# A change to a kernel

A Trainium2 kernel in raw Bass. Each change is traced through the code before it is run; then its result is given, and at the end why.

## The inputs

From the reference program:

~~~python
D_MODEL = 1024
BATCH = 1
SEQ = 256
DEPTH = 2
CTX_LEN = 256
GRID_W = 64
D_MIX = D_MODEL
DIFF_HEADS = 4
DIFF_HEAD_DIM = 32
DIFF_V_DIM = 2 * DIFF_HEAD_DIM
DIFF_WIDTH = DIFF_HEADS * DIFF_V_DIM
HGRN_HEADS = 4
HGRN_K = 128
HGRN_V = 128
HGRN_WIDTH = HGRN_HEADS * HGRN_V
HGRN_CHUNK = 32
SWA_Q_HEADS = 4
SWA_KV_HEADS = 2
SWA_GROUP = SWA_Q_HEADS // SWA_KV_HEADS
SWA_HEAD_DIM = 64
SWA_WIDTH = SWA_Q_HEADS * SWA_HEAD_DIM
WINDOW = 128
Q_BLOCK = 128
D_FF = 2816
N_EXPERTS = 8
TOP_K = 2
ROPE_BASE = 10000.0
NORM_EPS = 1e-6
IN_SIZES = (DIFF_WIDTH,) * 3 + (HGRN_WIDTH,) * 5 + (SWA_WIDTH, SWA_KV_HEADS * SWA_HEAD_DIM, SWA_KV_HEADS * SWA_HEAD_DIM)
D_IN = sum(IN_SIZES)
N_DENSE = (DEPTH + 1) // 2
N_MOE = DEPTH // 2
F32 = jnp.float32
kernel_name = 'hymba_style_diffusion_hybrid_trunk'
_drawn_inputs = setup_inputs
def setup_inputs(seed: int = 0) -> dict:
    key = jax.random.key(seed)
    ks = jax.random.split(key, 24)
    nrm = lambda k, shape, s: jax.random.normal(k, shape, F32) * s
    gain = lambda k, shape: 1.0 + 0.02 * jax.random.normal(k, shape, F32)
    return {
        'x': nrm(ks[0], (BATCH, SEQ, D_MODEL), 1.0),
        'c': nrm(ks[1], (BATCH, D_MODEL), 1.0),
        'ctx': nrm(ks[2], (BATCH, CTX_LEN, D_MODEL), 1.0),
        'c_ctx': nrm(ks[3], (D_MODEL,), 1.0),
        'ada_w': nrm(ks[4], (DEPTH, D_MODEL, 6 * D_MODEL), 0.5 * D_MODEL ** -0.5),
        'ada_b': nrm(ks[5], (DEPTH, 6 * D_MODEL), 0.02),
        'norm_mix_g': gain(ks[6], (DEPTH, D_MODEL)),
        'norm_ffn_g': gain(ks[7], (DEPTH, D_MODEL)),
        'w_in': nrm(ks[8], (DEPTH, D_MODEL, D_IN), D_MODEL ** -0.5),
        'w_out': nrm(ks[9], (DEPTH, D_MIX, D_MODEL), D_MIX ** -0.5),
        'diff_qk_norm_g': gain(ks[10], (DEPTH, 2, DIFF_HEAD_DIM)),
        'diff_lambda': nrm(ks[11], (DEPTH, 4, DIFF_HEAD_DIM), 0.1),
        'diff_subln_g': gain(ks[12], (DEPTH, DIFF_V_DIM)),
        'hgrn_lb_logits': nrm(ks[13], (2, DEPTH, HGRN_WIDTH), 0.5),
        'hgrn_norm_g': gain(ks[14], (DEPTH, HGRN_V)),
        'swa_qk_norm_g': gain(ks[15], (DEPTH, 2, SWA_HEAD_DIM)),
        'swa_sink': nrm(ks[16], (DEPTH, SWA_Q_HEADS), 0.5),
        'ffn_w1': nrm(ks[17], (N_DENSE, D_MODEL, D_FF), D_MODEL ** -0.5),
        'ffn_w3': nrm(ks[18], (N_DENSE, D_MODEL, D_FF), D_MODEL ** -0.5),
        'ffn_w2': nrm(ks[19], (N_DENSE, D_FF, D_MODEL), D_FF ** -0.5),
        'moe_router': nrm(ks[20], (N_MOE, D_MODEL, N_EXPERTS), D_MODEL ** -0.5),
        'moe_w1': nrm(ks[21], (N_MOE, N_EXPERTS, D_MODEL, D_FF), D_MODEL ** -0.5),
        'moe_w3': nrm(ks[22], (N_MOE, N_EXPERTS, D_MODEL, D_FF), D_MODEL ** -0.5),
        'moe_w2': nrm(ks[23], (N_MOE, N_EXPERTS, D_FF, D_MODEL), D_FF ** -0.5),
    }
def setup_inputs(seed=0):
    import zlib
    import numpy as np
    out = dict(_drawn_inputs(seed))
    spreads = {}
    factors = {'norm_mix_g': 6.389,
     'norm_ffn_g': 3.872,
     'diff_qk_norm_g': 8.0,
     'diff_lambda': 2.712,
     'diff_subln_g': 50.52,
     'hgrn_lb_logits': 8.0,
     'hgrn_norm_g': 6.904,
     'swa_qk_norm_g': 8.0,
     'swa_sink': 8.0}
    for name, (base, spread) in spreads.items():
        noise = np.random.default_rng([zlib.crc32(name.encode()), seed]).standard_normal(out[name].shape)
        drawn = base * np.exp(spread * noise) if base else spread * noise
        out[name] = jnp.asarray(drawn.astype(out[name].dtype))
    for name, factor in factors.items():
        out[name] = (out[name] * factor).astype(out[name].dtype)
    return out
~~~

## The kernel

This version passes the check below. Parts that the changes do not touch are left out, as marked.

~~~python
from contextlib import ExitStack
import math
import numpy as np
import concourse.bass as bass
import concourse.mybir as mybir
F32 = mybir.dt.float32
U8 = mybir.dt.uint8
BF16 = mybir.dt.bfloat16
I32 = mybir.dt.int32
ALU = mybir.AluOpType
ACT = mybir.ActivationFunctionType
AX = mybir.AxisListType
P = 128
D = 1024
KC = D // P
NT = 4
CTX_TILES, LAT_TILES = (0, 1), (2, 3)
DEPTH = 2
D_IN = 3840
D_FF = 2816
FC = D_FF // P
N_EXP = 8
# ... lines 23 to 50 left out
        for half, pos in enumerate((row, col)):
# ... lines 52 to 82 left out
def trunk(nc, t):
    ctx = ExitStack()
    with ctx:
# ... lines 86 to 88 left out
        def S(name):
            if name not in sems:
                sems[name] = ctx.enter_context(nc.semaphore(name))
            return sems[name]
        X = sb("X", [P, NT, D])
# ... lines 94 to 112 left out
        ROUT = sb("ROUT", [P, KC, N_EXP])
        NEGH = sb("NEGH", [P, 64])
        STAT = sb("STAT", [P, 3, 96])
        PS = ctx.enter_context(nc.psum_tensor("PS", [P, 8, 512], F32))
        def B(i):
            return PS[:, i, :]
        def kc(name, w=None):
            return K[:, K_AT[name]:K_AT[name] + (w or K_WIDTH[name])]
        ident = kc(K_ID)
        def A(at, *shape):
            n = int(np.prod(shape))
            a = int(at * 256)
            v = ARENA[:, a:a + n]
            names = "abcde"[:len(shape)]
            if len(shape) == 1:
                return v
            return v.rearrange(f"p ({' '.join(names)}) -> p {' '.join(names)}", **dict(zip(names[1:], shape[1:])))
# ... lines 130 to 133 left out
        FG = [A(56, NH, 512), A(64, NH, 512)]
        TB = [A(108, 1024), A(112, 1024)]
# ... lines 136 to 145 left out
        XN = A(24, NT, D)
        HT = A(0, KC, 512)
# ... lines 148 to 166 left out
            return v[:, 0], v[:, 1]
        ACTH, ACTL = parts(16, 44, FC, 512)
        HTH, HTL = parts(113, 16, KC, 512)
        MTH, MTL = parts(0, 16, KC, 512)
# ... lines 171 to 176 stand in the diff
            "qk_sq": 2, "qk_ss": 2, "qk_ms": 2, "qk_rstd": 2, "qk_x": 1 + NT, "qk_gained": 4, "qk_turned": 12,
            "qk_rotated": 4,
            "s_kt": 6, "s_kd": 6, "s_kv": 6, "s_st": 6 * NH, "s_o": NT, "s_ms": NT, "s_rstd": NT, "s_sq": NT * NH, "t_tp": 7,
            "t_act": 4, "t_dve": 3, "dp_x": NT, "o_gated": 2 * NT,
            "o_added": 2 * NT, "out_mm": 2 * NT}
# ... lines 182 to 187 left out
        def since(L, name):
            return L * in_layer0[name]
# ... lines 190 to 245 left out
        for L in range(DEPTH):
# ... lines 247 to 270 left out
            if L == 0:
                for key in FFN_LOADS:
# ... lines 273 to 276 left out
                    elif key[0] == "w2":
                        rows = min(4 * P, D_FF - 4 * P * n)
# ... lines 279 to 286 left out
        def raw_full(eng, key):
            it = items[key]
            eng.wait_ge(S(f"ring_full_{it['place']}"), it["full"])
            return it["raw"]
        def act_split(act, key):
# ... lines 292 to 294 left out
            act.activation(it["hi"], raw, ACT.Copy).then_inc(S("split_hi"), 1)
        def dve_split(dve, key):
            it = items[key]
            dve.wait_ge(S("split_hi"), it["number"])
            dve.tensor_tensor(it["lo"], it["raw"], it["hi"], ALU.subtract).then_inc(S("split_lo"), 1)
# ... lines 300 to 307 left out
        def stage_end(eng, me):
            eng.drain().then_inc(S(f"{me}_stage_done"), 1)
            stage_count[me] += 1
            for other in ENG:
                if other != me:
                    eng.wait_ge(S(f"{other}_stage_done"), stage_count[me])
# ... lines 314 to 327 left out
        for L in range(DEPTH):
# ... lines 329 to 353 left out
        def act_ada_row(act, L, i):
# ... lines 355 to 357 left out
            act.activation(MROW[L], B(ADA_ACC), ACT.Copy).then_inc(S("ada_row"), 1)
        def pe_ada_spread(pe, L, i, step):
# ... lines 360 to 368 left out
            else:
                rows = slice(32 * g, 32 * g + 2)
# ... lines 371 to 385 left out
        def dve_ada_gain(dve, L, m):
            g = {1: GMIX, 4: GFFN}[m]
            dve.wait_ge(S("ada_cp"), ada_first[L, 0 if m == 1 else 2] + 1)
            dve.scalar_tensor_tensor(out=MT[:, L, m, :, :], in0=MT[:, L, m, :, :], scalar=1.0, in1=bc(g[:, L, :], 2, 2),
                                     op0=ALU.add, op1=ALU.mult).then_inc(S("ada_gained"), 1)
        def norm_tiles(L, which):
            return list(range(NT)) if which == 0 else list(tiles(L))
        def act_squares(act, v):
            L, which = divmod(v, 2)
            tt = norm_tiles(L, which)
            for j, x in enumerate(tt):
                if v == 0 and x % 2 == 0:
                    act.wait_ge(S("ctx_loaded" if x == 0 else "x_loaded"), 16)
                if v == 2:
                    act.wait_ge(S("ffn_added"), 2 * x + 2)
                if which == 1:
# ... lines 402 to 407 stand in the diff
            n, tt, v = "norm_", norm_tiles(L, which), 2 * L + which
            if v == 0:
                act_setup(act)
# ... lines 411 to 414 left out
                act.wait_ge(S("ada_gained"), 1)
            if v == 1:
                act_split(act, SPLIT_ITEMS[0])
# ... lines 418 to 424 stand in the diff
            n, (L, which) = "norm_", divmod(v, 2)
            tt = norm_tiles(L, which)
            a, b = tt[0], tt[-1] + 1
# ... lines 428 to 430 left out
            pool.tensor_scalar(STAT[:, 1, a:b], STAT[:, 0, a:b], 1.0 / D, EPS, ALU.mult, ALU.add).then_inc(S(n + "ms"), 1)
            pool.wait_ge(S(n + "ms"), v + 1)
            pool.tensor_tensor(STAT[:, 2, a:b], STAT[:, 1, a:b], NEGH[:, 0:b - a], ALU.pow).then_inc(S(n + "rstd"), 1)
        def dve_norm(dve, L, which):
            n, tt, v = "norm_", norm_tiles(L, which), 2 * L + which
# ... lines 436 to 438 left out
            for x in tt:
                dve.tensor_scalar(XN[:, x, :], X[:, x, :], STAT[:, 2, x:x + 1], None, ALU.mult).then_inc(S(n + "xn"), 1)
# ... lines 441 to 443 left out
                dve.wait_ge(S("ada_gained"), 1)
            if v == 1:
                dve_split(dve, SPLIT_ITEMS[0])
# ... lines 447 to 453 stand in the diff
            n, tt, v = "norm_", norm_tiles(L, which), 2 * L + which
            nr = len({x // 2 for x in tt})
            pe.wait_ge(S(n + "xn"), 4 * v + len(tt))
            for k in range(KC):
                if v == 0 and k == 5:
                    pe_ada_mm(pe, 0, 3)
                    pe_ada_spread(pe, 0, 0, 0)
                ahead = 5 if v == 0 else 4
                if k >= ahead:
                    taken = k - ahead
                    pe.wait_ge(S(n + ("ht_act" if taken % 2 else "ht_dve")), 8 * v + nr * (taken // 2 + 1))
                for x in tt:
                    mm = pe.transpose(B(turn_bank(v, k))[:, P * x:P * x + P], XN[:, x, P * k:P * k + P], ident)
                mm.then_inc(S(n + "tp"), 1)
        FIRST = 6 * NT
        FILL_BANKS = (7, 6)
        def proj_places(L):
            seen = {"act": 0, "dve": 0}
            for n, (key, u, kind, c0, w, eng) in enumerate(proj_units(L)):
                i = seen[eng]
                seen[eng] += 1
                bank = FILL_BANKS[(n - FIRST) % 2] if n >= FIRST else i % 4 if eng == "act" else 4 + i % 3
                yield key, u, kind, w, eng, bank, i
# ... lines 477 to 485 left out
        def pe_proj_mm(pe, L, n, k):
            key, u, kind, w, eng, bank, i = list(proj_places(L))[n]
# ... lines 488 to 494 left out
        def pe_proj_first(pe, L):
            for n, (key, u, kind, w, eng, bank, i) in enumerate(list(proj_places(L))[:FIRST]):
# ... lines 497 to 502 left out
                if i >= banks:
                    pe.wait_ge(S(f"proj_{eng}"), since(L, f"proj_{eng}") + i - banks + 1)
                for k in range(KC):
                    if n == 0:
                        pe.wait_ge(S("norm_ht_act" if k % 2 else "norm_ht_dve"), 16 * L + 2 * (k // 2 + 1))
# ... lines 508 to 510 left out
        def pe_proj_fill(pe, L, step):
            j, k = divmod(step, KC)
            if k == 0:
                key, u, kind, w, eng, bank, i = list(proj_places(L))[FIRST + j]
# ... lines 515 to 521 left out
        def act_proj_one(act, L, n):
            key, u, kind, w, eng, bank, i = list(proj_places(L))[n]
# ... lines 524 to 527 left out
            elif key in ("bi", "bg"):
                act.activation((V if key == "bi" else G)[:, u, :], B(bank),
                               ACT.Copy if key == "bi" else ACT.Silu).then_inc(S("proj_act"), 1)
# ... lines 531 to 541 left out
        def dve_proj_one(dve, L, n):
            key, u, kind, w, eng, bank, i = list(proj_places(L))[n]
# ... lines 544 to 564 left out
        def dve_qk(dve, L):
# ... lines 566 to 572 left out
            dve.tensor_reduce(STAT[:, 0, 0:64], TMP.rearrange("p a (g d) -> p (a g) d", d=32), AX.X, ALU.add).then_inc(S(n + "ss"), 1)
            dve.tensor_reduce(STAT[:, 0, 64:88].rearrange("p (a g) -> p a g", g=6),
                              TMP2[:, :, 0:384].rearrange("p a (g d) -> p a g d", d=64), AX.X, ALU.add).then_inc(S(n + "ss"), 1)
# ... lines 576 to 589 left out
        def pool_qk(pool, L):
            n = "qk_"
            pool.wait_ge(S(n + "ss"), since(L, n + "ss") + 2)
            pool.tensor_scalar(STAT[:, 1, 0:64], STAT[:, 0, 0:64], 1.0 / 32, EPS, ALU.mult, ALU.add).then_inc(S(n + "ms"), 1)
            pool.tensor_scalar(STAT[:, 1, 64:88], STAT[:, 0, 64:88], 1.0 / 64, EPS, ALU.mult, ALU.add).then_inc(S(n + "ms"), 1)
# ... lines 595 to 598 left out
            for x in LAT_TILES:
                for src, dim, g, kcos, ksin in ((AQK[:, x, :], 32, 16, K_C32, K_S32),
# ... lines 601 to 616 left out
                    pool.tensor_tensor(src, TMP[:, x, 0:w], TMP2[:, x, 0:w], ALU.add).then_inc(S(n + "rotated"), 1)
# ... lines 618 to 632 left out
        def hgrn_double(eng, L, d, p, n_level):
            n, m, a = f"h{d}{p}_", LEVELS[n_level], first_query(L)
            def totals(level):
                flat = FG[d].rearrange("p a b -> p (a b)") if level % 2 == 0 else TB[d]
# ... lines 637 to 642 left out
            eng.wait_ge(S(f"h{p}_mm"), since(L, f"h{p}_mm") + n_level + 2)
            eng.wait_ge(S(n + "qp"), since(L, n + "qp") + 1)
            if n_level:
                eng.wait_ge(S(n + "upd"), since(L, n + "upd") + 3 * n_level)
            for g in range(2):
                qt = tv[:, g, a // (2 * m):, early]
                ins = eng.tensor_tensor(qv[:, g], qv[:, g], bc(qt, 2, m), ALU.mult)
            ins.then_inc(S(n + "upd"), 1)
            for g in range(2):
                ins = eng.tensor_tensor(kv[:, g], kv[:, g], bc(tv[:, g, :, late], 2, m), ALU.mult)
            ins.then_inc(S(n + "upd"), 1)
            new = totals(n_level + 1).rearrange("p (g b) -> p g b", g=2)
            eng.tensor_tensor(new, tv[:, :, :, 0], tv[:, :, :, 1], ALU.mult).then_inc(S(n + "upd"), 1)
# ... lines 656 to 660 left out
        def act_cross_keys(act, L, n_level, p):
# ... lines 662 to 664 left out
            for d in range(2):
# ... lines 666 to 669 left out
                act.activation(halves(KEX), halves(KE[d]), ACT.Copy).then_inc(S(f"h{p}_keys"), 1)
# ... lines 671 to 711 left out
        def dve_take(dve, L, p, n_level):
# ... lines 713 to 718 left out
            if n_level < 0:
                ins = dve.tensor_tensor(dst, src, bc(bc(ident, 1, nt), 1, 2), ALU.mult)
# ... lines 721 to 761 left out
        def pe_states(pe, L):
# ... lines 763 to 793 left out
        def act_states(act, L):
            n = "s_"
            rows, nt = out_rows(L)
            for i in range(3):
                for d in range(2):
# ... lines 799 to 801 left out
                    act.activation(KDT[:, d, :, :], B(4 * (i % 2) + d).rearrange("p (h k) -> p h k", k=P),
                                   ACT.Copy).then_inc(S(n + "kd"), 1)
# ... lines 804 to 808 left out
        def dve_states(dve, L):
            n = "s_"
            rows, nt = out_rows(L)
# ... lines 812 to 833 left out
        def pool_states(pool, L):
# ... lines 835 to 849 left out
        def dve_post(dve, L, step):
            n = "dp_"
            rows, nt = out_rows(L)
# ... lines 853 to 855 left out
            elif step == 1:
                dve.wait_ge(S(n + "sq"), L + 1)
                dve.tensor_reduce(STAT[:, 0, 0:NH * nt].rearrange("p (a g) -> p a g", g=NH),
                                  sq.rearrange("p a (g d) -> p a g d", d=64), AX.X, ALU.add).then_inc(S(n + "ss"), 1)
# ... lines 860 to 876 left out
        def pe_qkt(pe, L):
# ... lines 878 to 883 left out
            for b in range(7):
# ... lines 885 to 887 left out
                mm.then_inc(S(n + "tp"), 1)
        def act_qkt(act, L):
            for b in range(0, 7, 2):
                act.wait_ge(S("t_tp"), since(L, "t_tp") + b + 1)
                act.activation(QKT[:, b, :] if b < 4 else CT[:, b - 4, :], B(b), ACT.Copy).then_inc(S("t_act"), 1)
# ... lines 893 to 947 left out
        def act_att(act, L):
            n, us = "a_", units(L)
            act_proj_one(act, L, FIRST)
            for s in range(len(us) + 3):
# ... lines 952 to 970 left out
                if 2 <= s < len(us) + 2:
# ... lines 972 to 976 left out
                    act.activation(AT[:, u % 2, 0:nk], B(4)[:, 0:nk], ACT.Copy).then_inc(S(n + "at"), 1)
            act_proj_one(act, L, FIRST + NT - 1)
        def dve_att(dve, L):
            n, us = "a_", units(L)
            for s in range(len(us) + 4):
# ... lines 982 to 988 left out
                if s < len(us):
# ... lines 990 to 998 left out
                    else:
                        dve.tensor_reduce(AST[:, 0, s, 0:1], B(2 * (s % 2))[:, 0:nk], AX.X, ALU.max).then_inc(S(n + "mx"), 1)
# ... lines 1001 to 1003 left out
                if 1 <= s <= len(us):
# ... lines 1005 to 1008 left out
                    if kind == "D":
# ... lines 1010 to 1015 left out
                        dve.scalar_tensor_tensor(out=e, in0=EX[:, u % 4, 1, 0:nk], scalar=AST[:, 5, u, 0:1], in1=e,
                                                 op0=ALU.mult, op1=ALU.add).then_inc(S(n + "p"), 1)
                    else:
                        dve.tensor_tensor(AST[:, 5, u, 0:1], AST[:, 2, u, 0:1], AST[:, 3, u, 0:1], ALU.add).then_inc(S(n + "ratio"), 1)
# ... lines 1020 to 1028 left out
        def pe_out(pe, L):
            n, ts = "o_", list(tiles(L))
            for k in range(KC):
# ... lines 1032 to 1035 left out
                mm.then_inc(S(n + "tp"), 1)
            pe.wait_ge(S(n + "mt_lo"), KC * L + KC)
            for h in range(2):
                for half in range(2):
                    hi, lo = pe_parts(pe, ("out", L, h, half))
                    for i, x in enumerate(ts):
# ... lines 1042 to 1046 left out
                        if half == 1:
                            mm.then_inc(S("out_mm"), 1)
                    if half == 0:
                        mm.then_inc(S("out_half"), 1)
        def act_out(act, L):
# ... lines 1052 to 1054 left out
            for k in range(KC):
                act.wait_ge(S(n + "tp"), KC * L + k + 1)
                act.activation(MTH[:, k, a:], B(k % 4)[:, a:], ACT.Copy).then_inc(S(n + "mt_hi"), 1)
# ... lines 1058 to 1060 left out
        def dve_out(dve, L):
# ... lines 1062 to 1065 left out
            for k in range(KC):
                dve.wait_ge(S(n + "mt_hi"), KC * L + k + 1)
                dve.tensor_tensor(MTL[:, k, a:], B(k % 4)[:, a:], MTH[:, k, a:],
                                  ALU.subtract).then_inc(S(n + "mt_lo"), 1)
            for half in range(2):
                dve_split(dve, ("out", L, 1, half))
            for h in range(2):
                for j, x in enumerate(ts):
                    i = len(ts) * h + j
                    dve.wait_ge(S("out_mm"), since(L, "out_mm") + i + 1)
# ... lines 1076 to 1080 left out
                    dve.tensor_tensor(X[:, x, c], X[:, x, c], YT[:, i % 2, :], ALU.add).then_inc(S(n + "added"), 1)
# ... lines 1082 to 1142 left out
        def act_ffn(act):
            for k in range(KC):
                act.wait_ge(S("norm_ht_act" if k % 2 else "norm_ht_dve"), 8 + 2 * (k // 2 + 1))
                act.activation(HTH[:, k, :], HT[:, k, :], ACT.Copy).then_inc(S("in_hi"), 1)
            for key in SPLIT_ITEMS:
# ... lines 1148 to 1151 left out
                for c, chunk in enumerate(ffn_chunks(key)):
# ... lines 1153 to 1160 left out
                    else:
                        act.wait_ge(S("ffn_act"), i + 1)
                        act.activation(ACTH[:, i, :], UT[:, i % 4, :], ACT.Copy).then_inc(S("ffn_hi"), 1)
            act_squares(act, 2)
        def dve_ffn(dve):
            for k in range(KC):
                dve.wait_ge(S("in_hi"), k + 1)
                dve.tensor_tensor(HTL[:, k, :], HT[:, k, :], HTH[:, k, :], ALU.subtract).then_inc(S("in_lo"), 1)
            pending = []
            for key in SPLIT_ITEMS:
# ... lines 1171 to 1194 left out
                if key[0] == "w3":
                    for c in range(len(chunks)):
                        i = 4 * key[1] + c
                        dve.wait_ge(S("ffn_hi"), i + 1)
                        dve.tensor_tensor(ACTL[:, i, :], UT[:, i % 4, :], ACTH[:, i, :],
                                          ALU.subtract).then_inc(S("ffn_lo"), 1)
            for x in range(NT):
# ... lines 1202 to 1205 left out
                for h in range(2):
                    c = slice(512 * h, 512 * h + 512)
                    dve.wait_ge(S("ffn_gated"), 2 * x + h + 1)
                    dve.tensor_tensor(X[:, x, c], X[:, x, c], FTMP[:, 2 * x + h, :], ALU.add).then_inc(S("ffn_added"), 1)
        SLOTS = 96
        NPIECE, NSLOT = 24, 8
        HALF, HB = D_FF // 2, FC // 2
        RAW = [A(at, 3 * D) for at in (40, 52, 64, 76, 96, 108, 0, 12)]
        EARLY = 6
        WHI = [v.bitcast(BF16).rearrange("p (n two) -> p n two", two=2)[:, :, 1] for v in RAW]
        WLO = [A(at, 3 * D // 2).bitcast(BF16) for at in (24, 30, 88, 120, 126, 132, 138, 144)]
        UA = [A(150, HB * SLOTS), A(154.125, HB * SLOTS)]
        AEH = [v.bitcast(BF16).rearrange("p (n two) -> p n two", two=2)[:, :, 1] for v in UA]
        AEL = [A(158.25, HB * SLOTS // 2).bitcast(BF16), A(36, HB * SLOTS // 2).bitcast(BF16)]
        HEH, HEL = [A(at, KC * SLOTS // 2).bitcast(BF16).rearrange("p (k s) -> p k s", k=KC) for at in (38.0625, 94)]
        PG = [A(39.5625, SLOTS), A(95.5, SLOTS)]
        MOLD = BYTES
        PT = MOLD[:, 0:1024].bitcast(F32).rearrange("p (x s) -> p x s", x=2)
        PH = MOLD[:, 1024:1408].bitcast(BF16).rearrange("p (x s) -> p x s", x=2)
        XLP = GATE[:, 1, :, :].rearrange("p a n -> p (a n)").bitcast(BF16).rearrange("p (h x n) -> p h x n", h=2, x=2)
# ... lines 1226 to 1233 stand in the diff
        GT = MOLD[:, 1408:1408 + 8 * NIT].bitcast(F32).rearrange("p (x n) -> p x n", x=2)
# ... lines 1235 to 1266 stand in the diff
                then(dve.tensor_tensor(RT[:, 2, :, :], RT[:, 1, :, :], rev, ALU.mult))
                then(dve.tensor_reduce(RV[:, 2 + r, :], RT[:, 2, :, :], AX.X, ALU.max))
                then(dve.tensor_tensor(RT[:, 3 + r, :, :], RT[:, 2, :, :], bc(RV[:, 2 + r, :], 2, 8), ALU.is_equal))
                if r == 0:
                    then(dve.scalar_tensor_tensor(out=lg, in0=RT[:, 3, :, :], scalar=-3.0e38, in1=lg,
# ... lines 1272 to 1317 stand in the diff
                    body(c * N_EXP + e, e)
        def piece_words(q):
            return 2 * HALF if q < 16 else D * (YBLOCKS[q - 16][1] - YBLOCKS[q - 16][0])
        def sp_slot_free(sp, i, q):
            if q < 8:
                sp.wait_ge(S("m_used"), USED * i + 13 + q)
            elif q % 4 == 3:
# ... lines 1325 to 1332 stand in the diff
                half, k = q // 8, 2 * (q % 4)
                w = t["moe_w3" if q % 8 >= 4 else "moe_w1"][0, bass.ds(e, 1), P * k:P * k + 2 * P,
                                                           HALF * half:HALF * half + HALF]
                src = w.rearrange("a (k p) n -> p (a k) n", p=P)
                dst = RAW[q % NSLOT][:, 0:2 * HALF].rearrange("p (k n) -> p k n", k=2)
            else:
                c0, c1 = YBLOCKS[q - 16]
                w = t["moe_w2"][0, bass.ds(e, 1), P * c0:P * c1, :]
                src = w.rearrange("a (c p) n -> p (a c) n", p=P)
                dst = RAW[q % NSLOT][:, 0:D * (c1 - c0)].rearrange("p (c n) -> p c n", n=D)
            sp.dma_start(dst, src).then_inc(S(f"m_raw{q % NSLOT}"), 16)
        def sp_moe(sp):
# ... lines 1345 to 1351 stand in the diff
                    i, later = sp.snap(c * N_EXP + e), sp.snap(e + 1)
                    for q in range(NSLOT, NPIECE):
                        sp_piece(sp, i, e, q)
                    for q in range(NSLOT):
                        sp_piece(sp, i + 1, later, q)
                for q in range(NSLOT, NPIECE):
                    sp_piece(sp, c * N_EXP + N_EXP - 1, N_EXP - 1, q)
                for q in range(NSLOT):
                    sp_piece(sp, c * N_EXP + N_EXP, 0, q)
        def pe_gather(pe, i):
            pe.wait_ge(S("m_onehot"), 2 * i + 2)
            for k in range(KC):
                for n, (part, x) in enumerate(((XLH, 0), (XLH, 1), (XLL, 0), (XLL, 1))):
                    mm = pe.matmul(B(GBANK + k // 4)[:, SLOTS * (k % 4):SLOTS * (k % 4) + SLOTS],
                                   part[:, x, P * k:P * k + P], PH[:, x, :], start=n == 0, stop=n == 3)
                if k % 4 == 3:
                    mm.then_inc(S("m_gathered"), 1)
        def pe_scatter(pe, x):
# ... lines 1370 to 1382 stand in the diff
                hi, lo = WHI[q % NSLOT], WLO[q % NSLOT]
                for n in range(2):
                    k = 2 * (q % 4) + n
# ... lines 1386 to 1394 left out
                if q % 4 < 3:
                    mm.then_inc(S("m_used"), 1)
            def y_piece(i, q):
                pe.wait_ge(S("m_lo"), NPIECE * i + q + 1)
                hi, lo = WHI[q % NSLOT], WLO[q % NSLOT]
                c0, c1 = YBLOCKS[q - 16]
                for c in range(c0, c1):
                    if c in (0, HB):
                        pe.wait_ge(S("m_ae_lo"), 2 * i + c // HB + 1)
                    half, s0 = c // HB, SLOTS * (c % HB)
                    ah, al = AEH[half][:, s0:s0 + SLOTS], AEL[half][:, s0:s0 + SLOTS]
                    for h in range(2):
                        at = D * (c - c0) + 512 * h
                        for n, (x, y) in enumerate(((ah, hi), (ah, lo), (al, hi))):
                            mm = pe.matmul(B(YBANK + h)[0:SLOTS, :], x, y[:, at:at + 512], start=c == 0 and n == 0,
                                           stop=c == FC - 1 and n == 2)
                mm.then_inc(S("m_used"), 1)
            def body(i, e):
                pe.wait_ge(S("m_he_lo"), 2 * i + 2)
                pe.wait_ge(S("m_pt"), i + 1)
# ... lines 1415 to 1435 left out
                for x in range(2):
                    mm = pe.transpose(B(TBANK)[0:SLOTS, P * x:P * x + P], PG[x], ident)
                mm.then_inc(S("m_gt"), 1)
# ... lines 1439 to 1444 stand in the diff
                    body(pe.snap(c * N_EXP + e), e)
        def act_tokens(act, i):
            for h in range(2):
                act.wait_ge(S("m_gathered"), 2 * i + h + 1)
                act.activation(HEH[:, 4 * h:4 * h + 4, :], B(GBANK + h)[:, 0:4 * SLOTS].rearrange("p (k s) -> p k s", s=SLOTS),
                               ACT.Copy).then_inc(S("m_he_hi"), 1)
        def dve_tokens(dve, i):
            for h in range(2):
                dve.wait_ge(S("m_he_hi"), 2 * i + h + 1)
                dve.tensor_tensor(HEL[:, 4 * h:4 * h + 4, :], B(GBANK + h)[:, 0:4 * SLOTS].rearrange("p (k s) -> p k s", s=SLOTS),
                                  HEH[:, 4 * h:4 * h + 4, :], ALU.subtract).then_inc(S("m_he_lo"), 1)
        def dve_onehot(dve, i):
            for x in range(2):
                dve.tensor_scalar(PH[:, x, :], kc(K_IOTA, SLOTS), POS[:, x, bass.ds(i, 1)], None,
                                  ALU.is_equal).then_inc(S("m_onehot"), 1)
        def act_output(act):
            for h in range(2):
                act.activation(YE[0:SLOTS, 512 * h:512 * h + 512], B(YBANK + h)[0:SLOTS, :], ACT.Copy).then_inc(S("m_ye"), 1)
        def act_silu_u(act, i, half):
            for n, (b0, b1) in enumerate(GROUPS):
                act.wait_ge(S("m_full"), FULL * i + 6 * half + n + 1)
                act.activation(UA[half][:, SLOTS * b0:SLOTS * b1], B(UBANK + n)[:, 0:SLOTS * (b1 - b0)],
                               ACT.Silu).then_inc(S("m_u"), 1)
        def dve_add(dve, x, count):
            for h in range(2):
                dve.wait_ge(S("m_scattered"), count + h + 1)
                v = Y[:, x, 512 * h:512 * h + 512]
                dve.tensor_tensor(v, B(YBANK + h), v, ALU.add).then_inc(S("m_added"), 1)
        def dve_hidden(dve, i, half):
            for n, (b0, b1) in enumerate(GROUPS):
# ... lines 1475 to 1477 left out
                dve.tensor_tensor(v, B(VBANK + n)[:, 0:SLOTS * (b1 - b0)], v, ALU.mult).then_inc(S("m_hidden"), 1)
            dve.wait_ge(S("m_hidden"), 6 * i + 3 * half + 3)
            dve.tensor_tensor(AEL[half], UA[half], AEH[half], ALU.subtract).then_inc(S("m_ae_lo"), 1)
        def act_moe(act):
            def body(i, e):
                act.wait_ge(S("m_used"), USED * i + USED)
# ... lines 1484 to 1490 left out
            act.wait_ge(S("m_used"), n * (USED * N_EXP) + USED)
            act_output(act)
        def dve_moe(dve):
            def body(i, e):
                for q in range(NPIECE):
                    n = piece_words(q)
                    dve.wait_ge(S(f"m_raw{q % NSLOT}"), 16 * (3 * i + q // NSLOT + 1))
                    dve.tensor_tensor(WLO[q % NSLOT][:, 0:n], RAW[q % NSLOT][:, 0:n], WHI[q % NSLOT][:, 0:n],
                                      ALU.subtract).then_inc(S("m_lo"), 1)
# ... lines 1500 to 1512 left out
                    if q == 22:
                        dve.wait_ge(S("m_gt"), i + 1)
                        dve.tensor_copy(PT[0:SLOTS, :, :], B(TBANK)[0:SLOTS, 0:256].rearrange(
                            "p (a b) -> p a b", b=P)).then_inc(S("m_pt"), 1)
# ... lines 1517 to 1522 left out
        def dve_moe_last(dve):
            for j in range(4):
                v = Y[:, j // 2, 512 * (j % 2):512 * (j % 2) + 512]
                dve.tensor_tensor(v, B(4 + j), v, ALU.add).then_inc(S("y_added"), 1)
            dve.wait_ge(S("y_added"), 4)
        def dve_last(dve):
            dve.tensor_tensor(Y, Y, gate(1, 1, 1).unsqueeze(1).to_broadcast([P, 2, D]), ALU.mult).then_inc(S("y_gated"), 1)
            dve.wait_ge(S("y_gated"), 1)
            dve.tensor_tensor(X[:, 2:4, :], X[:, 2:4, :], Y, ALU.add).then_inc(S("x_done"), 1)
# ... lines 1532 to 1545 left out
        def pe_rows(pe):
            pe.wait_ge(S("rows_loaded"), 16 * len(ROW_LOADS))
            pe.transpose(B(ROWS_BANK)[:, 0:64], ROWS[0:64, :], ident[0:64, 0:64]).then_inc(S("rows_turned"), 1)
        def dve_setup(dve):
            step = [0]
            def then(ins):
                step[0] += 1
                ins.then_inc(S("setup_step"), 1)
                dve.wait_ge(S("setup_step"), step[0])
# ... lines 1555 to 1565 left out
            dve.tensor_tensor(LBT[:, 2, :, :], l1, LBT[:, 0, :, :], ALU.subtract).then_inc(S("lb_ready"), 1)
# ... lines 1567 to 1570 left out
            dve.sem_inc(S("lam_ready"), 1)
# ... lines 1572 to 1602 left out
        def _(sp):
            for r0, r1, src in ROW_LOADS:
                sp.dma_start(ROWS[r0:r1, :], src).then_inc(S("rows_loaded"), 16)
            sp.dma_start(K[:, :], t["consts"]).then_inc(S("consts_loaded"), 16)
            sp.dma_start(X[:, 0:2, :], t["ctx"][0].rearrange("(a p) n -> p a n", p=P)).then_inc(S("ctx_loaded"), 16)
            sp.dma_start(X[:, 2:4, :], t["x"][0].rearrange("(a p) n -> p a n", p=P)).then_inc(S("x_loaded"), 16)
            for key, it in items.items():
                if key[0] == "ada" and key[2] == 0:
                    L = key[1]
                    if L == 1:
                        for other in ENG:
                            sp.wait_ge(S(f"{other}_stage_done"), FFN_STAGE)
                    sp.dma_start(ADAB[L][0:12, :], t["ada_b"][L].rearrange("(a n) -> a n", n=512)).then_inc(
                        S("adab_loaded"), 16)
                for sem, value in it["place_free"]:
                    sp.wait_ge(S(sem), value)
                for dst, src in it["loads"]:
                    sp.dma_start(dst, src).then_inc(S(f"ring_full_{it['place']}"), 16)
            sp_moe(sp)
            sp.wait_ge(S("x_done"), 1)
            sp.dma_start(t["out"][0].rearrange("(a p) n -> p a n", p=P), X[:, 2:4, :]).then_inc(S("stored"), 16)
            sp.wait_ge(S("stored"), 16)
        @block.tensor
        def _(pe):
            pe.wait_ge(S("consts_loaded"), 16)
            pe_rows(pe)
            pe.wait_ge(S("sc_ready"), 1)
            for j in range(3):
                pe_ada_mm(pe, 0, j)
# ... lines 1632 to 1650 stand in the diff
            stage_end(pe, "pe")
        @block.scalar
        def _(act):
            act_load(act)
            act_silu_c(act)
            for L in range(DEPTH):
                for stage in (act_mix, act_levels, act_states, act_out):
                    if stage:
                        stage(act, L)
                    stage_end(act, "act")
# ... lines 1661 to 1671 stand in the diff
        @block.gpsimd
        def _(pool):
            for L in range(DEPTH):
                if L == 0:
# ... lines 1676 to 1688 stand in the diff
            dve_fill(dve)
            for L in range(DEPTH):
                dve_mix(dve, L)
                stage_end(dve, "dve")
                dve_levels(dve, L)
                stage_end(dve, "dve")
                dve_states(dve, L)
                stage_end(dve, "dve")
                dve_out(dve, L)
                stage_end(dve, "dve")
# ... lines 1699 to 1711 stand in the diff
            dve_moe_last(dve)
            dve_last(dve)
_INS = ['x', 'c', 'ctx', 'c_ctx', 'ada_w', 'ada_b', 'norm_mix_g', 'norm_ffn_g', 'w_in', 'w_out',
        'diff_qk_norm_g', 'diff_lambda', 'diff_subln_g', 'hgrn_lb_logits', 'hgrn_norm_g',
# ... lines 1716 to 1730 left out
~~~

## The check

Each version is built for the chip and then run in the instruction-level simulator with its race detector on. The run must end, and the outputs must be finite and agree with the reference within bounds. A version can fail by a data race, a semaphore race, a deadlock, NaN or inf, wrong values, a read of memory that it has not written, or a refusal by the build. The simulator fills memory that was never written with NaN and refuses most reads of bytes that still belong to an earlier tile.

## Change 1, to the kernel above

~~~diff
--- before.py
+++ after.py
@@ -171,6 +171,8 @@
         WSPLIT = [parts(61 + 16 * i, 16, KC, 512) for i in range(2)]
         HSPLIT = [parts(145 + 8 * i, 8, KC // 2, 512) for i in range(2)]
         UT = A(93, 4, 512)
+        HTR = A(150, KC, 256)
+        LGT = A(158.5, 256)
         FTMP = A(61, 8, 512)
         in_layer0 = {
             "proj_mm": 8 * NT, "proj_act": 5 * NT, "proj_dve": 3 * NT,
@@ -402,6 +404,8 @@
                     act.wait_ge(S("o_added"), since(L, "o_added") + len(tt) + j + 1)
                 act.activation(SQX[v][:, x, :], X[:, x, :], ACT.Square,
                                accum_out=STAT[:, 0, x:x + 1]).then_inc(S("norm_ss"), 1)
+        def normed(v, k, r):
+            return HTR[:, k, :] if v == 3 else HT[:, k, 256 * r:256 * r + 256]
         def turn_bank(v, k):
             return (0, 1, 2, 3, 5, 0, 1, 2)[k] if v == 0 else k % 4
         def act_norm(act, L, which):
@@ -418,7 +422,7 @@
             for k in range(1, KC, 2):
                 act.wait_ge(S(n + "tp"), KC * v + k + 1)
                 for r in sorted({x // 2 for x in tt}):
-                    act.activation(HT[:, k, 256 * r:256 * r + 256], B(turn_bank(v, k))[:, 256 * r:256 * r + 256], ACT.Identity,
+                    act.activation(normed(v, k, r), B(turn_bank(v, k))[:, 256 * r:256 * r + 256], ACT.Identity,
                                    bias=MT[:, L, 3 * which, k, r:r + 1],
                                    scale=MT[:, L, 3 * which + 1, k, r:r + 1]).then_inc(S(n + "ht_act"), 1)
         def pool_norm(pool, v):
@@ -447,7 +451,7 @@
             for k in range(0, KC, 2):
                 dve.wait_ge(S(n + "tp"), KC * v + k + 1)
                 for r in sorted({x // 2 for x in tt}):
-                    dve.tensor_scalar(HT[:, k, 256 * r:256 * r + 256], B(turn_bank(v, k))[:, 256 * r:256 * r + 256],
+                    dve.tensor_scalar(normed(v, k, r), B(turn_bank(v, k))[:, 256 * r:256 * r + 256],
                                       MT[:, L, 3 * which + 1, k, r:r + 1], MT[:, L, 3 * which, k, r:r + 1],
                                       ALU.mult, ALU.add).then_inc(S(n + "ht_dve"), 1)
         def pe_norm(pe, L, which):
@@ -1226,8 +1230,8 @@
         XLH, XLL = XLP[:, 0], XLP[:, 1]
         YE = GATE[:, 0, 1, :]
         Y = X[:, 0:2, :]
-        RT = A(16, 9, 2, N_EXP)
-        RV = A(17, 8, 2)
+        RT = A(160.3125, 9, 2, N_EXP)
+        RV = A(160.875, 8, 2)
         NROUNDS = 3
         NIT = NROUNDS * N_EXP + 1
         POS = sb("POS", [P, 2, NIT])
@@ -1235,32 +1239,64 @@
         CNT = MOLD[:, 1776:1792].bitcast(F32)
         NROUND = sb("NROUND", [P, 1], I32)
         def pe_route(pe):
+            n = "norm_"
+            def logits(k):
+                pe.wait_ge(S(n + ("ht_act" if k % 2 else "ht_dve")), 24 + k // 2 + 1)
+                return pe.matmul(B(LBANK)[0:N_EXP, 0:256], ROUT[:, k, :], HTR[:, k, :], start=k == 0, stop=k == KC - 1)
+            def rows(x, k):
+                return pe.transpose(B(2 * x + k // 4)[:, P * (k % 4):P * (k % 4) + P], HTR[:, k, P * x:P * x + P], ident)
+            pe.wait_ge(S("m_pt"), 1)
+            zeros = PT.rearrange("p x s -> p (x s)").bitcast(BF16)
+            pe.sem_inc(S("m_used"), USED - 1)
+            for h in range(2):
+                mm = pe.matmul(B(YBANK + h)[0:SLOTS, :], zeros[:, 0:SLOTS], zeros, start=True, stop=True)
+            mm.then_inc(S("m_used"), 1)
+            pe.wait_ge(S(n + "xn"), 14)
+            for k in range(KC):
+                if k >= 4:
+                    logits(k - 4)
+                for x in LAT_TILES:
+                    mm = pe.transpose(B(turn_bank(3, k))[:, P * x:P * x + P], XN[:, x, P * k:P * k + P], ident)
+                mm.then_inc(S(n + "tp"), 1)
+            for k in range(4, KC):
+                mm = logits(k)
+            mm.then_inc(S("r_logits"), 1)
+            for k in range(4):
+                mm = rows(0, k)
+            mm.then_inc(S("r_rows"), 1)
+            pe.wait_ge(S("r_lgt"), 1)
             for x in range(2):
-                for k in range(KC):
-                    mm = pe.matmul(B(0)[:, 8 * x:8 * x + 8], HT[:, k, 256 + P * x:384 + P * x], ROUT[:, k, :],
-                                   start=k == 0, stop=k == KC - 1)
-            mm.then_inc(S("r_logits"), 1)
-            for x in range(2):
-                for k in range(KC):
-                    mm = pe.transpose(B(4 + 2 * x + k // 4)[:, P * (k % 4):P * (k % 4) + P],
-                                      HT[:, k, 256 + P * x:384 + P * x], ident)
-            mm.then_inc(S("r_rows"), 1)
+                mm = pe.transpose(B(LTBANK)[:, 8 * x:8 * x + 8], LGT[0:N_EXP, P * x:P * x + P], ident[0:N_EXP, 0:N_EXP])
+            mm.then_inc(S("r_turned"), 1)
+            for j in range(1, 4):
+                for k in range(4):
+                    mm = rows(j // 2, 4 * (j % 2) + k)
+                mm.then_inc(S("r_rows"), 1)
             pe.wait_ge(S("r_sel"), 1)
             one, tri = kc(K_ONE), kc(K_TRI)
-            pe.matmul(B(1)[:, 0:8], tri, RT[:, 8, 0, :], start=True, stop=True)
-            pe.matmul(B(1)[:, 8:16], one, RT[:, 8, 0, :], start=True, stop=False)
-            pe.matmul(B(1)[:, 8:16], tri, RT[:, 8, 1, :], start=False, stop=True)
-            pe.matmul(B(1)[:, 16:24], one, RT[:, 8, 0, :], start=True, stop=False)
-            pe.matmul(B(1)[:, 16:24], one, RT[:, 8, 1, :], start=False, stop=True).then_inc(S("r_pos"), 1)
+            pos = B(LBANK)
+            pe.matmul(pos[:, 0:8], tri, RT[:, 8, 0, :], start=True, stop=True)
+            pe.matmul(pos[:, 8:16], tri, RT[:, 8, 1, :], start=True, stop=False)
+            pe.matmul(pos[:, 8:16], one, RT[:, 8, 0, :], start=False, stop=True).then_inc(S("r_pos"), 1)
+            pe.matmul(pos[:, 16:24], one, RT[:, 8, 0, :], start=True, stop=False)
+            pe.matmul(pos[:, 16:24], one, RT[:, 8, 1, :], start=False, stop=True).then_inc(S("r_pos"), 1)
+            pe.wait_ge(S("r_low"), 4)
+            pe_gather(pe, 0)
         def dve_route(dve):
             step = [0]
             def then(ins):
                 step[0] += 1
                 ins.then_inc(S("r_step"), 1)
                 dve.wait_ge(S("r_step"), step[0])
+            def low_rows(j):
+                x, c = j // 2, slice(512 * (j % 2), 512 * (j % 2) + 512)
+                dve.wait_ge(S("r_high"), j + 1)
+                dve.tensor_tensor(XLL[:, x, c], B(j), XLH[:, x, c], ALU.subtract).then_inc(S("r_low"), 1)
             dve.wait_ge(S("r_logits"), 1)
+            dve.tensor_copy(LGT[0:N_EXP, :], B(LBANK)[0:N_EXP, 0:256]).then_inc(S("r_lgt"), 1)
+            dve.wait_ge(S("r_turned"), 1)
             lg, rev = RT[:, 0, :, :], kc(K_REV).rearrange("p (x e) -> p x e", e=8)
-            then(dve.tensor_copy(lg, B(0)[:, 0:16].rearrange("p (x e) -> p x e", e=8)))
+            then(dve.tensor_copy(lg, B(LTBANK)[:, 0:16].rearrange("p (x e) -> p x e", e=8)))
             for r in range(2):
                 then(dve.tensor_reduce(RV[:, r, :], lg, AX.X, ALU.max))
                 then(dve.tensor_tensor(RT[:, 1, :, :], lg, bc(RV[:, r, :], 2, 8), ALU.is_equal))
@@ -1272,46 +1308,55 @@
                                                   op0=ALU.mult, op1=ALU.add))
             then(dve.tensor_tensor(RV[:, 4, :], RV[:, 1, :], RV[:, 0, :], ALU.subtract))
             dve.tensor_tensor(RT[:, 8, :, :], RT[:, 3, :, :], RT[:, 4, :, :], ALU.add).then_inc(S("r_sel"), 1)
+            low_rows(0)
+            low_rows(1)
+            then(dve.memset(POS[:, :, NROUNDS * N_EXP:NIT], -1.0))
+            dve.wait_ge(S("r_pos"), 1)
+            pos = B(LBANK)[:, 0:16].rearrange("p (x e) -> p x e", e=8)
+            then(dve.scalar_tensor_tensor(out=RT[:, 7, :, :], in0=pos, scalar=1.0, in1=RT[:, 8, :, :],
+                                          op0=ALU.add, op1=ALU.mult))
+            for c in range(NROUNDS):
+                then(dve.tensor_scalar(POS[:, :, N_EXP * c:N_EXP * c + N_EXP], RT[:, 7, :, :], -1.0 - SLOTS * c, None, ALU.add))
+                if c == 0:
+                    dve_onehot(dve, 0)
+                    low_rows(2)
+                    low_rows(3)
+            dve.wait_ge(S("r_pos"), 2)
+            then(dve.tensor_reduce(CNT[:, 0:1], B(LBANK)[:, 16:24], AX.X, ALU.max))
+            then(dve.tensor_scalar(CNT[:, 1:2], CNT[:, 0:1], float(SLOTS), 1.0, ALU.is_gt, ALU.add))
+            then(dve.tensor_scalar(CNT[:, 2:3], CNT[:, 0:1], float(2 * SLOTS), None, ALU.is_gt))
+            then(dve.tensor_tensor(CNT[:, 3:4], CNT[:, 1:2], CNT[:, 2:3], ALU.add))
+            dve.tensor_copy(NROUND[:, :], CNT[:, 3:4]).then_inc(S("r_rounds"), 1)
             dve.wait_ge(S("r_exp"), 1)
             then(dve.tensor_scalar(RV[:, 6, :], RV[:, 5, :], 1.0, None, ALU.add))
             then(dve.reciprocal(RV[:, 6, :], RV[:, 6, :]))
             then(dve.tensor_tensor(RV[:, 7, :], RV[:, 5, :], RV[:, 6, :], ALU.mult))
             then(dve.tensor_tensor(RT[:, 5, :, :], RT[:, 3, :, :], bc(RV[:, 6, :], 2, 8), ALU.mult))
             then(dve.tensor_tensor(RT[:, 6, :, :], RT[:, 4, :, :], bc(RV[:, 7, :], 2, 8), ALU.mult))
-            then(dve.memset(POS[:, :, NROUNDS * N_EXP:NIT], -1.0))
             for c in range(NROUNDS):
                 then(dve.tensor_tensor(GT[:, :, N_EXP * c:N_EXP * c + N_EXP], RT[:, 5, :, :], RT[:, 6, :, :], ALU.add))
-            dve.wait_ge(S("r_pos"), 1)
-            pos = B(1)[:, 0:16].rearrange("p (x e) -> p x e", e=8)
-            then(dve.scalar_tensor_tensor(out=RT[:, 7, :, :], in0=pos, scalar=1.0, in1=RT[:, 8, :, :],
-                                          op0=ALU.add, op1=ALU.mult))
-            for c in range(NROUNDS):
-                then(dve.tensor_scalar(POS[:, :, N_EXP * c:N_EXP * c + N_EXP], RT[:, 7, :, :], -1.0 - SLOTS * c, None, ALU.add))
-            then(dve.tensor_reduce(CNT[:, 0:1], B(1)[:, 16:24], AX.X, ALU.max))
-            then(dve.tensor_scalar(CNT[:, 1:2], CNT[:, 0:1], float(SLOTS), 1.0, ALU.is_gt, ALU.add))
-            then(dve.tensor_scalar(CNT[:, 2:3], CNT[:, 0:1], float(2 * SLOTS), None, ALU.is_gt))
-            then(dve.tensor_tensor(CNT[:, 3:4], CNT[:, 1:2], CNT[:, 2:3], ALU.add))
-            then(dve.tensor_copy(NROUND[:, :], CNT[:, 3:4]))
-            dve.wait_ge(S("r_high"), 4)
+            dve_tokens(dve, 0)
+            dve.wait_ge(S("m_cleared"), 1)
+        def act_route(act):
             for j in range(4):
-                x, c = j // 2, slice(512 * (j % 2), 512 * (j % 2) + 512)
-                dve.tensor_tensor(XLL[:, x, c], B(4 + j), XLH[:, x, c], ALU.subtract)
-            dve.memset(Y, 0.0)
-            dve.memset(PT, 0.0)
-        def act_route(act):
+                act.wait_ge(S("r_rows"), j + 1)
+                act.activation(XLH[:, j // 2, 512 * (j % 2):512 * (j % 2) + 512], B(j),
+                               ACT.Copy).then_inc(S("r_high"), 1)
             act.wait_ge(S("r_sel"), 1)
             act.activation(RV[:, 5, :], RV[:, 4, :], ACT.Exp).then_inc(S("r_exp"), 1)
-            act.wait_ge(S("r_rows"), 1)
-            for j in range(4):
-                act.activation(XLH[:, j // 2, 512 * (j % 2):512 * (j % 2) + 512], B(4 + j),
-                               ACT.Copy).then_inc(S("r_high"), 1)
+            act_tokens(act, 0)
+        def pool_clear(pool):
+            pool.memset(PT, 0.0).then_inc(S("m_pt"), 1)
+            pool.memset(Y, 0.0).then_inc(S("m_cleared"), 1)
         UBANK, VBANK, YBANK, GBANK, TBANK = 0, 3, 6, 0, 2
+        LBANK, LTBANK = 4, 5
         GROUPS = [(0, 4), (4, 8), (8, HB)]
         YBLOCKS = [(3 * j, 3 * j + 3) for j in range(6)] + [(18, 20), (20, 22)]
         USED, FULL = 20, 12
         def uv_bank(bank0, b):
             return B(bank0 + b // 4)[:, SLOTS * (b % 4):SLOTS * (b % 4) + SLOTS]
         def rounds(eng, body):
+            eng.wait_ge(S("r_rounds"), 1)
             n = eng.value_load(NROUND[0:1, 0:1], min_val=1, max_val=NROUNDS)
             with eng.Fori(0, n) as c:
                 with eng.Fori(0, N_EXP) as e:
@@ -1325,8 +1370,11 @@
                 sp.wait_ge(S("m_full"), FULL * i + 3 * (q // 4 - 1))
             else:
                 sp.wait_ge(S("m_used"), USED * i + USED + 3 * (q // 4 - 2) + q % 4 + 1)
-        def sp_piece(sp, i, e, q):
-            sp_slot_free(sp, i, q)
+        def sp_piece(sp, i, e, q, first=False):
+            if not first:
+                sp_slot_free(sp, i, q)
+            elif q == EARLY:
+                sp.wait_ge(S("out_mm"), since(1, "out_mm") + 4)
             if q == 16:
                 sp.sem_inc(S("m_w2_next"), 1)
             if q < 16:
@@ -1345,7 +1393,8 @@
             for other in ENG:
                 sp.wait_ge(S(f"{other}_stage_done"), EARLY_STAGE)
             for q in range(NSLOT):
-                sp_piece(sp, 0, 0, q)
+                sp_piece(sp, 0, 0, q, first=True)
+            sp.wait_ge(S("r_rounds"), 1)
             n = sp.value_load(NROUND[0:1, 0:1], min_val=1, max_val=NROUNDS)
             with sp.Fori(0, n) as c:
                 with sp.Fori(0, N_EXP - 1) as e:
@@ -1370,13 +1419,6 @@
             for h in range(2):
                 pe.matmul(B(YBANK + h), PT[0:SLOTS, x, :], YE[0:SLOTS, 512 * h:512 * h + 512], start=True,
                           stop=True).then_inc(S("m_scattered"), 1)
-        def pe_moe_first(pe):
-            pe.sem_inc(S("m_used"), NSLOT - EARLY)
-            flat = PT.rearrange("p x s -> p (x s)")
-            for h in range(2):
-                for a in (0, 256):
-                    pe.matmul(B(YBANK + h)[0:SLOTS, a:a + 256], PT[:, 0, 0:SLOTS], flat, start=True, stop=True)
-            pe_gather(pe, 0)
         def pe_moe(pe):
             def uv_piece(i, q, bank0):
                 pe.wait_ge(S("m_lo"), NPIECE * i + q + 1)
@@ -1439,6 +1481,7 @@
                 pe_gather(pe, i + 1)
                 for q in range(18, NPIECE):
                     y_piece(i, q)
+            pe.wait_ge(S("r_rounds"), 1)
             n = pe.value_load(NROUND[0:1, 0:1], min_val=1, max_val=NROUNDS)
             with pe.Fori(0, n) as c:
                 for e in range(N_EXP):
@@ -1632,19 +1675,13 @@
             for L in range(DEPTH):
                 for stage in (pe_mix, pe_levels, pe_states, pe_out):
                     stage(pe, L)
-                    if L == 1 and stage == pe_states:
-                        pe.sem_inc(S("m_used"), USED - NSLOT + EARLY)
                     stage_end(pe, "pe")
-                pe_norm(pe, L, 1)
                 if L == 0:
+                    pe_norm(pe, L, 1)
                     pe_ffn(pe)
+                    stage_end(pe, "pe")
                 else:
-                    pe.wait_ge(S("norm_ht_act"), 28)
-                    pe.wait_ge(S("norm_ht_dve"), 28)
                     pe_route(pe)
-                stage_end(pe, "pe")
-            pe_moe_first(pe)
-            stage_end(pe, "pe")
             pe_moe(pe)
             stage_end(pe, "pe")
             pe_moe_last(pe)
@@ -1661,11 +1698,9 @@
                 act_norm(act, L, 1)
                 if L == 0:
                     act_ffn(act)
+                    stage_end(act, "act")
                 else:
                     act_route(act)
-                stage_end(act, "act")
-            act_tokens(act, 0)
-            stage_end(act, "act")
             act_moe(act)
             stage_end(act, "act")
             stage_end(act, "act")
@@ -1676,13 +1711,15 @@
                     pool_norm(pool, 0)
                 for stage in (pool_qk, pool_levels, pool_states):
                     stage(pool, L)
+                    if L == 1 and stage == pool_states:
+                        pool_clear(pool)
                     stage_end(pool, "pool")
                 pool_norm(pool, 2 * L + 1)
                 stage_end(pool, "pool")
                 if L == 0:
                     pool_norm(pool, 2)
-                stage_end(pool, "pool")
-            for _ in range(3):
+                    stage_end(pool, "pool")
+            for _ in range(2):
                 stage_end(pool, "pool")
         @block.vector
         def _(dve):
@@ -1699,13 +1736,9 @@
                 dve_norm(dve, L, 1)
                 if L == 0:
                     dve_ffn(dve)
+                    stage_end(dve, "dve")
                 else:
                     dve_route(dve)
-                stage_end(dve, "dve")
-            dve.sem_inc(S("m_pt"), 1)
-            dve_onehot(dve, 0)
-            dve_tokens(dve, 0)
-            stage_end(dve, "dve")
             dve_moe(dve)
             stage_end(dve, "dve")
             stage_end(dve, "dve")
~~~

### Trace

1. Hunks in order.
- New arena views `HTR = A(150, KC, 256)` and `LGT = A(158.5, 256)`.
- `normed` sends the v == 3 norm output to `HTR`, in `act_norm` and `dve_norm`.
- `RT` moves to 160.3125, `RV` to 160.875.
- `pe_route` takes over the zero matmuls (banks 6, 7), `m_used`, the v == 3 transposes (banks 0–3), logits (bank 4), turned logits (bank 5), rows (banks 0–3), positions (bank 4), gather 0 (banks 0, 1).
- `dve_route` gains `low_rows`, the `LGT` copy, `dve_onehot`, `r_rounds`, `dve_tokens`, an `m_cleared` wait; its memsets go.
- `act_route` is reordered and gains `act_tokens`; `pool_clear` is new; `LBANK, LTBANK = 4, 5`.
- `rounds`, `sp_moe`, `pe_moe` wait on `r_rounds`; `sp_piece` gains `first`.
- `pe_moe_first` goes; two `stage_end` calls go per engine.

2. Layout; `A` counts KiB. `HTR` is 150–158, `LGT` 158.5–159.5, `AEL[0]` holds 528 words, 158.25–160.3125. `RT` holds 144 words, 160.3125–160.875; `RV` ends at 160.9375. `HTR` lies over `UA[0]` and `UA[1]` (150–158.25), `LGT` over `AEL[0]`. The size of `ARENA` is left out.

3. Are those overlaps ordered? `UA` is written by `act_silu_u` behind `m_full`, which TensorE raises after its last `HTR` read; the PSUM page of the Trainium skill states that matmuls complete in program order. VectorE writes `AEL[0]` after its wait on `r_turned`, which the last `LGT` reader raises. Both overlaps hold.

4. Stage counts. Before: TensorE 5 + 5 + 1 + 2 = 13; GpSimd 5 + 5 + 3 = 13. After: TensorE 5 + 4 + 2 = 11; ScalarE 5 + 4 + 2 = 11; VectorE 5 + 4 + 2 = 11; GpSimd 5 + 4 + 2 = 11. The barriers pair up.

5. `m_used` before the loop: (USED − 1) + 1 = 20, equal to the old 14 + 6. `act_moe` trip 0 waits for 20, reached only by the increment on the last zero matmul. The sync queue no longer waits on values 13–20, since `first=True` skips them; its next piece, q = 8, waits `m_used` ≥ 20 + 0 + 0 + 1 = 21. No printed wait is met by the bare `sem_inc` to 19.

6. Slots 6 and 7 (`RAW` at 0–12, 12–24) load after `out_mm` ≥ since + 4, which is 2 halves × 2 latent tiles, the last matmul reading `MTH`/`MTL` at 0–16. `HT`, `RT` and `RV` have left 0–24 and `XN` begins at 24. The place of `SQX[3]` is left out.

7. Zero matmuls. `PT` is 256 fp32, 512 bf16 columns; `zeros[:, 0:96]` against `zeros` gives [96, 512], one bank. GpSimd writes `PT` in SBUF and TensorE waits `m_pt` ≥ 1, the one increment replacing `dve.sem_inc(S("m_pt"), 1)`. What else `BYTES` and `X[:, 0:2]` hold during the layer 1 states stage is partly left out; in layer 1 `dve_out` and the norm after it (v == 3) use latent tiles only.

8. Norm banks. Transposes k = 4 reuse bank 0 after `logits(0)` waits `ht_dve` ≥ 25; k = 7 after `logits(3)` waits `ht_act` ≥ 26. The old formula gives 24 + (taken // 2 + 1), the same numbers. `logits(6)` and `logits(7)` wait for 28 on each, so `rows` overwrites banks 0–3 only after every norm read.

9. Rows: x = 0 fills banks 0, 1 and x = 1 banks 2, 3; group j raises `r_rows` to j + 1. ScalarE reads bank j behind it, and `low_rows(j)` follows `r_high` ≥ j + 1. `pe_gather` rewrites banks 0, 1 behind `r_low` ≥ 4. Each bank has one user at a time.

10. Logits route. Bank 4 receives [8, 256]; VectorE copies it behind `r_logits`; TensorE turns it into bank 5 behind `r_lgt`; VectorE reads bank 5 behind `r_turned`. The position matmuls rewrite bank 4 behind `r_sel`, which comes after the copy (`r_lgt`, `r_turned`, then the `r_step` chain). No conflict up to this point.

11. Position matmuls. Five matmuls write bank 4. The third now carries `.then_inc(S("r_pos"), 1)` and so does the fifth. VectorE runs `dve.wait_ge(S("r_pos"), 1)` and then reads `B(LBANK)[:, 0:16]`. In the old code the only increment sat on the fifth matmul, so the read followed all writes.

12. Does anything keep that read apart from matmuls four and five, `pos[:, 16:24]`? TensorE has no wait between the third and fourth; its next wait is `r_low` ≥ 4, after both. VectorE's earlier waits in `dve_route` are `r_logits`, `r_turned`, `r_high` 1 and 2 and `r_step`; `r_high` derives from the row transposes, issued, like what raises `r_logits` and `r_turned`, before all five matmuls. `r_pos` ≥ 2 is awaited only later, before the `CNT` reduce. So TensorE writes columns 16:24 and VectorE reads columns 0:16 of bank 4, on all 128 partitions, with no order either way. The PSUM page of the Trainium skill states that two engines on one bank and quadrant collide even on disjoint columns. This is a bank conflict, and the missing order is there on every schedule.

13. Cycle test. TensorE's `r_low` ≥ 4 needs `low_rows(3)`, which needs `r_pos` ≥ 1 and `r_high` ≥ 4, both raised earlier. `r_exp` precedes `act_tokens` on ScalarE, and `dve_tokens` waits on `m_he_hi`, fed by gather 0 behind `m_onehot` ≥ 2. The waits form a chain with no loop.

14. Same-engine neighbours. `dve_onehot(dve, 0)` reads `POS[:, x, 0]` after the `then` on the c = 0 write. The Exp reads `RV[:, 4, :]`, completed by its `then` before `r_sel` is raised. `NROUND` is read by all four queues behind `r_rounds`, attached to the copy.

15. Removed barriers. `m_raw` waits and `m_cleared` cover the first expert's weights and `Y`. `XN` (24–40) lies under `WLO[0..1]`, `HEH`, `AEL[1]` and `PG[0]`; their writers follow the VectorE and ScalarE waits on `norm_tp`, raised by the last `XN` reads.

16. Weighing. Counts, shapes and stage numbers agree, and no deadlock is found. One fault stands: the VectorE read of bank 4 released by `r_pos` ≥ 1 while TensorE still owes two writes to the same bank. It is met in `dve_route` of layer 1, before any expert runs. The forecast is a failure by a PSUM bank conflict; the remaining doubt is whether the detector judges by bank or by bytes, since the columns are disjoint.

Verdict before the run: it fails with a data race (chance of passing: 27 in 100).

### Result

The version failed with a data race.

~~~text
PsumBankConflict: PSUM bank conflict (core 0): DVE READ(PS) and the earlier PE WRITE(PS) both use PSUM bank 4, partitions 0-31, and nothing orders them: the earlier instruction is PE instruction #3654 and engine DVE is only synchronized with PE instructions through #3652.
Prior Instruction I-4852 :  PE Matmult out=[dt.float32@PS_set+2064:[[4096, 128], [1, 8]]] in=[dt.float32@ARENA_set+41176:[[41216, 128], [1, 8]], dt.float32@K_set+256:[[1456, 128], [1, 128]]] start_tensor_calc=False stop_tensor_calc=True tile_size=(128, 128) tile_position=(0, 0)  update:S[r_pos]++1
Current Instruction I-18724 : DVE TensorScalarPtr wait:S[r_pos]>=1 out=[dt.float32@ARENA_set+41152:[[41216, 128], [1, 16]]] in=[dt.float32@PS_set+2048:[[4096, 128], [1, 16]], 1, dt.float32@ARENA_set+41168:[[41216, 128], [1, 16]]] op0=AluOpType.add reverse0=False op1=AluOpType.mult reverse1=False apply_transpose=False is_tensor_scalar_addr=False is_scalar_tensor_tensor=True is_tensor_tensor_scan=False negate_second_output=False  update:S[r_step]++1
~~~

## Trying a fix

Steps 11 and 12 found this: TensorE #3654 is matmul five (PS+2064, bank 4 columns 16:24), while `r_pos` ≥ 1 orders VectorE only through #3652, matmul three. The counts need another bank; bank 5 is free after `r_sel`, and the early position read stays.

~~~diff
--- before.py
+++ after.py
@@ -1279,6 +1279,6 @@
             pe.matmul(pos[:, 8:16], tri, RT[:, 8, 1, :], start=True, stop=False)
             pe.matmul(pos[:, 8:16], one, RT[:, 8, 0, :], start=False, stop=True).then_inc(S("r_pos"), 1)
-            pe.matmul(pos[:, 16:24], one, RT[:, 8, 0, :], start=True, stop=False)
-            pe.matmul(pos[:, 16:24], one, RT[:, 8, 1, :], start=False, stop=True).then_inc(S("r_pos"), 1)
+            pe.matmul(B(LTBANK)[:, 16:24], one, RT[:, 8, 0, :], start=True, stop=False)
+            pe.matmul(B(LTBANK)[:, 16:24], one, RT[:, 8, 1, :], start=False, stop=True).then_inc(S("r_pos"), 1)
             pe.wait_ge(S("r_low"), 4)
             pe_gather(pe, 0)
@@ -1323,5 +1323,5 @@
                     low_rows(3)
             dve.wait_ge(S("r_pos"), 2)
-            then(dve.tensor_reduce(CNT[:, 0:1], B(LBANK)[:, 16:24], AX.X, ALU.max))
+            then(dve.tensor_reduce(CNT[:, 0:1], B(LTBANK)[:, 16:24], AX.X, ALU.max))
             then(dve.tensor_scalar(CNT[:, 1:2], CNT[:, 0:1], float(SLOTS), 1.0, ALU.is_gt, ALU.add))
             then(dve.tensor_scalar(CNT[:, 2:3], CNT[:, 0:1], float(2 * SLOTS), None, ALU.is_gt))
~~~

The position read has bank 4 to itself once `r_pos` reaches 1, and the count read in bank 5 follows `r_pos` ≥ 2. VectorE's earlier read of bank 5 completes before `r_sel`; the expert loop writes that bank only after `r_rounds`, which follows the count read. Semaphore counts are unchanged. The remaining risk is a later fault in the removed barriers or in left-out users of `BYTES` and the arena, which the first stop could have hidden. Chance of passing: 85 in 100.

The patched version passed the check.

The run confirms that separate banks remove the conflict and that no other fault stops the check; the patched version was not run on a chip. The patch cures the fault: the counts go to bank 5, and the position read still starts at the first `r_pos`, so neither that overlap nor any part of the change is given up. No other printed place needs the same mend. The forecast's reserve about left-out users of `BYTES` and the arena met no failure.

## Why change 1 failed

The PSUM page of the Trainium skill gives the rule: two engines may not use one bank and quadrant unordered, even on disjoint columns. That page reports a collision error and wrong read data on trn2, so a chip is exposed whenever the accesses overlap in time (not run). Before the change, the single `r_pos` increment sat on the last of the five matmuls, which ordered the position read after every write to its bank.

The trace in hindsight. The forecast was right, and step 12 decided it. Some side remarks were false, none of them touching the verdict. Step 5 splits the old `m_used` total as 14 + 6; with `USED` 20, `NSLOT` 8 and `EARLY` 6, the old increments were `USED - NSLOT + EARLY` = 18 and `NSLOT - EARLY` = 2, so only the total of 20 was right. Step 15 rests VectorE's order after the last `XN` reads on `norm_tp`, but `dve_norm` waits at k = 6 for 31 at most, while the last transposes, k = 7, raise it to 32; VectorE is ordered behind them by its wait on `r_logits`. Step 1 says that the memsets of `dve_route` go, but only those of `Y` and `PT` do; the `POS` memset stays, moved earlier. The failing run settles the doubt of step 16: between two engines in PSUM, the detector judges by bank and partition quadrant, not by bytes. The row step 41216 in the message gives the `ARENA` size that step 2 lacked, 161 KiB, above the end of `RV` at 160.9375. Steps 2, 6 and 7 flagged left-out lines; steps 3, 5 and 15 also leaned on unprinted loop bodies. No second fault was named, and the patched version showed none.

To carry over. When a semaphore increment is added earlier in a run of matmuls to release another engine's PSUM access sooner, list the matmuls after that increment and check that each one that writes the same bank and quadrant is ordered against that access by a wait; disjoint columns do not separate them.
